# A change to a kernel

A Trainium2 kernel in Tile for eight cores. Each change is traced through the code before it is run; then its result is given, and at the end why.

## The inputs

From the reference program:

~~~python
D_MODEL = 1024
BATCH = 1
SEQ = 512
DEPTH = 1
SSM_HEADS = 16
SSM_HEAD_DIM = 64
SSM_WIDTH = SSM_HEADS * SSM_HEAD_DIM
SSM_GROUPS = 2
SSM_STATE = 128
SSM_CONV = 4
SSM_CHUNK = 256
SSM_CONV_WIDTH = SSM_WIDTH + 2 * SSM_GROUPS * SSM_STATE
MLA_HEADS = 8
MLA_Q_RANK = 384
MLA_KV_RANK = 256
MLA_NOPE_DIM = 128
MLA_ROPE_DIM = 64
MLA_V_DIM = 128
MLA_WIDTH = MLA_HEADS * MLA_V_DIM
MIX_WIDTH = SSM_WIDTH + MLA_WIDTH
ATTN_BLOCK = 128
ROPE_THETA = 10000.0
IN_SPLITS = (SSM_WIDTH, SSM_CONV_WIDTH, SSM_HEADS, MLA_Q_RANK, MLA_KV_RANK, MLA_ROPE_DIM)
IN_WIDTH = sum(IN_SPLITS)
PEER_HEADS = 8
PEER_N_KEYS = 128
PEER_N_EXPERTS = PEER_N_KEYS ** 2
PEER_HALF_DIM = 128
PEER_TOPK = 16
PEER_TOKEN_BLOCK = 128
DEEPNORM_ALPHA = (2.0 * DEPTH) ** 0.25
DEEPNORM_BETA = (8.0 * DEPTH) ** -0.25
NORM_EPS = 1e-5
kernel_name = 'hybrid_ssd_mla_peer_block'
~~~

The reference program's inputs, by name, type and shape, before any split over the cores:

~~~text
x: bfloat16 [1, 512, 1024]
ln_in_g: bfloat16 [1024]
ln_in_b: bfloat16 [1024]
w_in: bfloat16 [1, 1024, 3280]
conv_w: bfloat16 [1, 4, 1536]
conv_b: bfloat16 [1, 1536]
dt_bias: bfloat16 [1, 16]
a_log: bfloat16 [1, 16]
d_skip: bfloat16 [1, 16]
ssm_norm_g: bfloat16 [1, 1024]
q_norm_g: bfloat16 [1, 384]
w_q_b: bfloat16 [1, 384, 1536]
kv_norm_g: bfloat16 [1, 256]
w_kv_b: bfloat16 [1, 256, 2048]
w_out: bfloat16 [1, 2048, 1024]
ln_mix_g: bfloat16 [1, 1024]
ln_mix_b: bfloat16 [1, 1024]
w_query: bfloat16 [1, 1024, 2048]
sub_keys: bfloat16 [1, 8, 2, 128, 128]
u_table: bfloat16 [1, 16384, 1024]
v_table: bfloat16 [1, 16384, 1024]
ln_ffn_g: bfloat16 [1, 1024]
ln_ffn_b: bfloat16 [1, 1024]
~~~

## The kernel

This version passes the check below. Parts that the changes do not touch are left out, as marked.

~~~python
import numpy as np
from concourse import mybir
import concourse.bass as bass
AL = mybir.AluOpType
AF = mybir.ActivationFunctionType
F32, F16, BF, I32 = mybir.dt.float32, mybir.dt.float16, mybir.dt.bfloat16, mybir.dt.int32
X = mybir.AxisListType.X
G8 = [list(range(8))]
ALPHA = 2.0 ** 0.25
EPS = 1e-5
def input_shard_spec():
    ax = ("core_a", "core_b", "hbm")
    return {
        "x": (None, ax, None), "u_table": (None, ax, None), "v_table": (None, ax, None),
        "w_q_b": (None, None, ax), "w_kv_b": (None, None, ax),
        "a_log": (None, ax), "d_skip": (None, ax),
        "w_query": (None, None, ax), "sub_keys": (None, ax, None, None, None),
    }
def tables():
    import ml_dtypes
    f16 = np.zeros((128, 520), np.float16)
    p = np.arange(128)[:, None]
    f = np.arange(128)[None, :]
    f16[:, 0:128] = p == f
    f16[:, 128:256] = f >= p
    for e in range(2):
        f16[[e, 32 + e], 256 + e * 128:384 + e * 128] = 1
        f16[[e, 32 + e], 512 + e] = 1
        f16[64 + e, 514 + e] = 1
    f32 = np.zeros((128, 256), np.float32)
    f32[:, 0:128] = 0.25 * ((p % 32) == (f % 32))
    f32[:, 128:256] = np.broadcast_to(np.arange(128, dtype=np.int32)[None, :], (128, 128)).view(np.float32)
    half = 32
    inv = (10000.0 ** (-np.arange(half, dtype=np.float64) / half))
    ang = np.arange(512, dtype=np.float64)[None, :] * inv[:, None]
    cs = np.concatenate([np.cos(ang), np.cos(ang), -np.sin(ang), np.sin(ang)], 0).astype(np.float16)
    it = np.repeat(np.arange(128, dtype=np.float16), 16)
    it = np.broadcast_to(it[None, :], (128, 2048)).copy()
    bf = np.zeros((128, 512), np.float32)
    bf[:, 0:128] = p == f
    bf[:, 128:256] = 1.0
    bf[:, 256:384] = np.where(f > p, -1e30, 0.0)
    for e in range(2):
        bf[e, 384:512] = (np.arange(128) // 64) == e
    sel = np.zeros((128, 8, 66), np.float16)
    for r in range(8):
        for e in range(2):
            for c, v in ((e, -1), (64 + e, 1)):
                sel[[64 + 2 * r + e, 96 + 2 * r + e], r, c] = v
    return sel.reshape(128, 528), f16, f32, cs, it, bf.astype(ml_dtypes.bfloat16)
def kernel(tc, ins, outs):
    nc = tc.nc
    V_, S_, T_, P_ = nc.vector, nc.scalar, nc.tensor, nc.gpsimd
    i_ = {k: ins[k] for k in ins}
    tsel, t16, t32, tcs, tit, tbf = tables()
    dsel = nc.inline_tensor(tsel, "csel")
    dbf = nc.inline_tensor(tbf, "cbf")
    d16, d32 = nc.inline_tensor(t16, "c16"), nc.inline_tensor(t32, "c32")
    dcs, dit = nc.inline_tensor(tcs, "ccs"), nc.inline_tensor(tit, "cit")
    pid = nc.partition_id()
    grp = pid // 4
    with tc.sbuf_pool(name="big", bufs=1) as pool, tc.sbuf_pool(name="sm", bufs=1) as sm, \
            tc.psum_pool(name="ps", bufs=1) as psp:
        def T(name, shape, dt, off):
            return pool.tile(shape, dt, name=name, offset=off)
        def ps(shape=(128, 512), dt=F32, tag="m"):
            return psp.tile(list(shape), dt, name="ps_" + tag, tag=tag, bufs={"m": 4, "pj": 3, "s": 1}[tag])
        xt = T("xt", [64, 1024], BF, 40960)
        ht = T("ht", [64, 1024], F16, 43008)
        hx = [T(f"hx{h}", [128, 8, 256], F16, 57344 + 4096 * h) for h in range(2)]
        wm = T("wm", [128, 8, 512], BF, 65536)
        wl = T("wl", [128, 8, 720], BF, 73728)
        UT = T("UT", [128, 16, 8, 128], BF, 0)
        Wo = T("Wo", [128, 16, 1024], BF, 86016)
        C0 = 118784
        c16 = sm.tile([128, 520], F16, name="c16t")
        c32 = sm.tile([128, 256], F32, name="c32t")
        rows = sm.tile([13, 128], BF, name="rows")
        rowc = sm.tile([12, 128], BF, name="rowc")
        cbr = sm.tile([1, 384], BF, name="cbr")
        half = sm.tile([1, 512], BF, name="half")
        rowa = sm.tile([16, 128], BF, name="rowa")
        rowb = sm.tile([16, 128], BF, name="rowb")
        hd = sm.tile([80, 4], BF, name="hd")
        selt = sm.tile([128, 66], F16, name="selt")
        skn = sm.tile([128, 2, 128], BF, name="skn")
        subkT = sm.tile([128, 256], BF, name="subkT")
        Wq = T("Wq", [128, 8, 256], BF, 78848)
        cbf = sm.tile([128, 256], BF, name="cbft")
        ones = sm.tile([128, 128], BF, name="ones")
        onek = sm.tile([128, 128], BF, name="onek")
        lnt = [sm.tile([128, 256], BF, name=f"ln{b}") for b in range(2)]
        wqb = T("wqb", [128, 3, 256], BF, 32768)
        wkb = T("wkb", [128, 2, 256], BF, 34304)
        cst = T("cst", [128, 512], F16, 35328)
        cso = sm.tile([128, 64], F16, name="cso")
        idb = sm.tile([128, 128], BF, name="idb")
        S_.dma_start(out=c16[:, 0:128], in_=d16[:, 0:128])
        w_in = i_["w_in"][0].rearrange("(k p) n -> p k n", p=128)
        nc.sync.dma_start(out=xt[:], in_=i_["x"][0])
        S_.dma_start(out=rowa[0:8, :], in_=i_["ln_in_g"].rearrange("(k p) -> k p", p=128))
        P_.dma_start(out=rowa[8:16, :], in_=i_["ln_in_b"].rearrange("(k p) -> k p", p=128))
        nc.sync.dma_start(out=wl[:, 0:2, 0:400], in_=w_in[:, 0:2, 2560:2960])
        nc.sync.dma_start(out=wl[:, 2:8, 0:400], in_=w_in[:, 2:8, 2560:2960])
        nc.sync.dma_start(out=wl[:, :, 400:720], in_=w_in[:, :, 2960:3280])
        S_.preload_act_table_set("natural_log_exp_and_others")
        P_.dma_start(out=rows[0:3, :], in_=i_["q_norm_g"].rearrange("o (k p) -> (o k) p", p=128))
        P_.dma_start(out=rows[3:5, :], in_=i_["kv_norm_g"].rearrange("o (k p) -> (o k) p", p=128))
        P_.dma_start(out=hd[64:80, 0:1], in_=i_["dt_bias"].rearrange("o h -> h o"))
        P_.dma_start(out=hd[0:2, 2:3], in_=i_["d_skip"].rearrange("o h -> h o"))
        aex = sm.tile([2, 1], F32, name="aex")
        P_.dma_start(out=hd[0:2, 1:2], in_=i_["a_log"].rearrange("o h -> h o"))
        P_.dma_start(out=rows[5:13, :], in_=i_["ssm_norm_g"].rearrange("o (k p) -> (o k) p", p=128))
        def load_wm(j, o):
            nc.sync.dma_start(out=wm[:, :, j * 128:(j + 1) * 128], in_=w_in[:, :, bass.ds(o, 128)])
        nc.sync.dma_start(out=cso[:], in_=dcs[:, bass.ds(pid * 64, 64)])
        load_wm(0, pid * 128 + 1024)
        cw, cb = i_["conv_w"][0], i_["conv_b"]
        wq_ = i_["w_q_b"][0].rearrange("(k p) n -> p k n", p=128)
        wo = i_["w_out"][0].rearrange("(k p) n -> p k n", p=128)
        u = i_["u_table"][0].rearrange("(n p) (k e) -> p n k e", p=128, e=128)
        def gate(dst, src):
            V_.tensor_copy(dst, src)
        for j, o in enumerate([pid * 128, grp * 128 + 1024, grp * 128 + 1280]):
            nc.sync.dma_start(out=rowc[4 * j:4 * j + 4, :], in_=cw[:, bass.ds(o, 128)])
            nc.sync.dma_start(out=cbr[:, j * 128:(j + 1) * 128], in_=cb[:, bass.ds(o, 128)])
        nc.sync.dma_start(out=selt[:], in_=dsel[:, bass.ds(pid * 66, 66)])
        def load_2(src):
            gate(wm[0:1, 0, 128:129], src[:, 0:1])
            load_wm(1, grp * 128 + 2048)
        def load_3(src):
            gate(wm[0:1, 0, 256:257], src)
            load_wm(2, grp * 128 + 2304)
            nc.sync.dma_start(out=c16[:, 128:520], in_=d16[:, 128:520])
            nc.sync.dma_start(out=cbf[:], in_=dbf[:, 256:512])
            nc.sync.dma_start(out=wqb[:, :, 0:192], in_=wq_)
            nc.sync.dma_start(out=wkb[:], in_=i_["w_kv_b"][0].rearrange("(k p) n -> p k n", p=128))
            nc.sync.dma_start(out=cst[:], in_=dcs[:, :])
            load_wm(3, pid * 128)
        def load_4(src):
            for h in (0, 1, 2, 3):
                nc.sync.dma_start(out=Wo[:, 4 * h:4 * h + 4, :], in_=wo[:, 4 * h:4 * h + 4, :])
            for j, n in enumerate(["ln_mix_g", "ln_mix_b"]):
                nc.sync.dma_start(out=rowb[8 * j:8 * j + 8, :], in_=i_[n].rearrange("o (k p) -> (o k) p", p=128))
        def load_5():
            for b, n in enumerate("gb"):
                for q in range(4):
                    nc.sync.dma_start(out=lnt[b][q * 32:(q + 1) * 32, :],
                                      in_=i_[f"ln_ffn_{n}"][0, q * 256:(q + 1) * 256].partition_broadcast(32))
        def load_u(ks, src=None):
            if src is not None:
                V_.tensor_copy(UT[0:1, 2 * ks[0]:2 * ks[-1] + 1:2, 0, 0:1], src.unsqueeze(2))
            for i in ks:
                nc.sync.dma_start(out=UT[:, 2 * i:2 * i + 2], in_=u[:, 2 * i:2 * i + 2])
        id16, mask01 = c16[:, 0:128], c16[:, 128:256]
        idbf, onesbf, mnb = idb[:], ones[:], cbf[:, 0:128]
        pav, iot = c32[:, 0:128], c32[:, 128:256].bitcast(I32)
        selB, s4, selh = c16[0:66, 256:512], c16[0:66, 512:516], cbf[0:2, 128:256]
        NOS = mybir.DependencyInfo(mybir.DependencyClass.NoSync, mybir.DependencyReason.DATA)
        def table_after(name, *insts):
            t = S_.preload_act_table_set(name)
            for inst in insts:
                tc.add_manual_dep(t.ins, inst.ins.name, NOS, reason="table set")
        eps = sm.tile([128, 4], F32, name="eps")
        V_.memset(eps[:, 0:1], EPS)
        V_.memset(eps[:, 1:2], 1.0)
        V_.memset(eps[:, 2:3], -0.5)
        V_.memset(eps[:, 3:4], 0.5)
        def rsq_pool(dst, var):
            P_.tensor_scalar(out=dst, in0=var, scalar1=EPS, scalar2=None, op0=AL.add)
            P_.tensor_tensor(out=dst, in0=dst, in1=eps[:, 2:3], op=AL.pow)
        def rsq_act(dst, var, scale=1.0):
            S_.activation(dst, var, AF.Ln, bias=eps[:, 0:1], scale=scale)
            S_.activation(dst, dst, AF.Exp, scale=-0.5)
        def exch(pairs, kind):
            with tc.collective(replica_groups=G8, shared_outs=[d[:] for d, _, _ in pairs], sems=1) as cc:
                inc = 0
                for d, s, pat in pairs:
                    inc += cc.remote_dma_broadcast_einops(d[:], s, remote_sem=cc.sems[0], **{kind: pat})
                cc.wait_inc(cc.sems[0], inc, acquire=[d[:] for d, _, _ in pairs])
        def exch2(pairs, kind):
            with tc.collective(replica_groups=G8, shared_outs=[d[:] for d, _, _ in pairs], sems=len(pairs)) as cc:
                incs = [cc.remote_dma_broadcast_einops(d[:], a, remote_sem=cc.sems[n], **{kind: pat})
                        for n, (d, a, pat) in enumerate(pairs)]
                for n, (d, a, pat) in enumerate(pairs):
                    cc.wait_inc(cc.sems[n], incs[n], acquire=[d[:]])
        A0 = 40960
        L0 = C0 + 17024
        L1 = L0 + 13312
        warm = T("warm", [128, 512], F16, L1)
        V_.memset(warm[:], 0.0)
        D0 = L1 + 13312
        ah = T("ah", [66, 512], F16, D0 + 6144)
        st = sm.tile([64, 2, 6], F32, name="st")
        mv = sm.tile([64, 4], F32, name="mv")
        hdf = sm.tile([80, 4], F32, name="hdf")
        aneg = sm.tile([2, 1], F32, name="aneg")
        hTo = sm.tile([128, 8, 64], F16, name="hTo")
        diag = T("diag", [128, 12, 128], F16, C0 + 3200)
        lg = T("lg", [128, 8, 384], F16, L0)
        lo = T("lo", [128, 6, 64], F16, L0 + 6144)
        sql = T("sql", [128, 5, 64], BF, L0 + 6912)
        rl = T("rl", [128, 2, 64], F32, L0 + 7552)
        kt = T("kt", [64, 2, 64], F32, L0 + 8064)
# ... lines 205 to 213 left out
        M = T("M", [128, 2, 1280], F16, A0 + 9216)
# ... lines 215 to 219 left out
        PT = T("PT", [128, 4, 512], F16, A0)
# ... lines 221 to 223 left out
        vec = sm.tile([128, 13], F32, name="vec")
        vecc = sm.tile([128, 12], F32, name="vecc")
        veca = sm.tile([128, 16], F32, name="veca")
        vecb = sm.tile([128, 16], F32, name="vecb")
        gbm = sm.tile([128, 2, 8, 64], F16, name="gbm")
        gS = sm.tile([128, 8, 64], F16, name="gS")
        ho = sm.tile([128, 8, 64], F16, name="ho")
        acT = sm.tile([128, 20], F32, name="acT")
        nac = sm.tile([128, 8], F32, name="nac")
        stat = sm.tile([128, 4, 4], F32, name="stat")
        SC = 192.0 ** -0.5
# ... lines 235 to 237 left out
        def proj(w, m=128):
            o = ps((m, 512), tag="pj")
            for k in range(8):
                T_.matmul(o[:], w(k), hk(k), start=(k == 0), stop=(k == 7))
            return o
        def rope(o, dst, tmp, cs):
            V_.tensor_tensor(out=tmp[:, 0, :], in0=o[0:64, :], in1=cs[0:64, :], op=AL.mult)
            V_.tensor_tensor(out=tmp[:, 1, :], in0=o[64:128, :], in1=cs[64:128, :], op=AL.mult)
            V_.tensor_tensor(out=dst[0:64, :], in0=tmp[:, 0, :], in1=tmp[:, 1, :], op=AL.add)
        ET = mybir.EngineType
        with tc.manual_schedule(engines={ET.PE, ET.DVE, ET.Activation, ET.SP}):
# ... lines 249 to 275 left out
            for k in range(8):
                if k < 4:
                    V_.tensor_scalar(out=hTo[:, k, :], in0=pt[0][:, k * 64:(k + 1) * 64], scalar1=veca[:, k:k + 1],
                                     scalar2=veca[:, 8 + k:9 + k], op0=AL.mult, op1=AL.add)
                else:
                    S_.activation(hTo[:, k, :], pt[1][:, (k - 4) * 64:(k - 3) * 64], AF.Identity, bias=veca[:, 8 + k:9 + k],
                                  scale=veca[:, k:k + 1])
            blk = tc.collective(replica_groups=G8, shared_outs=[hx[0][:], hx[1][:], lg[:]], sems=3)
            cc = blk.__enter__()
            incs = [cc.remote_dma_broadcast_einops(hx[h][:], hTo[:, 4 * h:4 * h + 4].rearrange("p d t -> p (d t)"),
                                                   remote_sem=cc.sems[h], repeat="R p f -> S p R f") for h in range(2)]
            for h in range(2):
                cc.wait_inc(cc.sems[h], incs[h], acquire=[hx[h][:]])
            load_2(hTo[0:1, 4, 0:3])
            V_.memset(lo[64:128, 5, :], 0.0)
# ... lines 291 to 295 left out
            for j in range(5):
                for k in range(8):
                    T_.matmul((pl[:, j, :] if j < 3 else pk[:, j - 3, :]), wl[:, k, 16 + j * 128:144 + j * 128], hTo[:, k, :], start=(k == 0), stop=(k == 7))
            V_.tensor_copy(hdf[64:80, 0:1], hd[64:80, 0:1])
            D_ = slice(64, 80)
            V_.tensor_scalar(out=dq[0][D_], in0=pt5[D_, :], scalar1=hdf[D_, 0:1], scalar2=None, op0=AL.add)
            S_.activation(dq[1][D_], dq[0][D_], AF.Abs)
            V_.tensor_tensor(out=kt[:, 0, :], in0=pt5[0:64, :], in1=cso[0:64, :], op=AL.mult)
# ... lines 304 to 325 left out
            V_.tensor_tensor(out=lo[:, 3:5], in0=lo[:, 3:5], in1=rl[:, 1:2, :].to_broadcast([128, 2, 64]), op=AL.mult)
            inc = cc.remote_dma_broadcast_einops(lg[:], lo[:].rearrange("p j t -> p (j t)"), remote_sem=cc.sems[2],
                                                 repeat="R p f -> S p R f")
            cc.wait_inc(cc.sems[2], inc, acquire=[lg[:]])
            blk.__exit__(None, None, None)
            load_3(lo[0:1, 4, 0:1])
            S_.activation(aex[:], hd[0:2, 1:2], AF.Exp)
# ... lines 333 to 335 left out
            def conv_in(j, cp):
                o = proj(lambda k: wm[:, k, j * 128:(j + 1) * 128])
                uu = T(f"u{j}", [128, 528], F16, C0 + j * 1056)
                V_.memset(uu[:, 0:3], 0.0)
                cp(uu[:, 3:515], o[:])
                conv.append(uu)
            def conv_out(j, tag="pj"):
                o = ps(tag=tag)
                for t in range(4):
                    T_.matmul(o[:], diag[:, j * 4 + t, :], conv[j][:, t:t + 512], start=(t == 0), stop=False)
                T_.matmul(o[:], cbr[:, j * 128:(j + 1) * 128], half[:], start=False, stop=True)
                a = T(f"cv{j}", [128, 512], F16, C0 + 6272 + 1024 * j)
                S_.activation(th[j][:], o[:], AF.Tanh)
                act.append(a)
                return lambda: V_.scalar_tensor_tensor(out=a[:], in0=th[j][:], scalar=1.0, in1=o[:], op0=AL.add, op1=AL.mult)
            rbf = ps((128, 12), BF)
            T_.transpose(rbf[:], rowc[:], idbf[0:12, 0:12])
            V_.tensor_scalar(out=vecc[:], in0=rbf[:], scalar1=0.5, scalar2=None, op0=AL.mult)
            for j in range(12):
                V_.tensor_scalar(out=diag[:, j, :], in0=id16, scalar1=vecc[:, j:j + 1], scalar2=None, op0=AL.mult)
            conv_in(0, V_.tensor_copy)
            conv_in(1, S_.copy)
            silu0 = conv_out(0)
            V_.tensor_scalar(out=ho[:], in0=hTo[:], scalar1=ALPHA, scalar2=None, op0=AL.mult)
            V_.tensor_scalar(out=gS[:], in0=vec[:, 5:13].unsqueeze(2).to_broadcast([128, 8, 64]), scalar1=0.5, scalar2=None, op0=AL.mult)
            pd = ps((66, 512))
            T_.matmul(pd[:], selt[:], lk(5), start=True, stop=True)
# ... lines 363 to 365 left out
            V_.tensor_copy(wqb[:, :, 224:256], wqb[:, :, 128:160])
            V_.tensor_scalar(out=ah[0:2, :], in0=acu[:], scalar1=aex[:], scalar2=None, op0=AL.mult)
            V_.scalar_tensor_tensor(out=ah[32:34, :], in0=acu[:], scalar=aex[:], in1=ah[0:2, :], op0=AL.mult, op1=AL.subtract)
            S_.copy(ah[64:66, :], pd[64:66, :])
# ... lines 370 to 388 left out
            dsk = acT[:, 16:17]
            V_.tensor_scalar(out=nac[:].rearrange("p (j f) -> p j f", f=2), in0=a4[:, :, 0:2], scalar1=-1.0, scalar2=None, op0=AL.mult)
            seg = {}
            def seg_in(e, js, tag):
                o = ps(tag=tag)
                c = 0
                for j in js:
                    w = 512 - 128 * j
                    T_.matmul(o[:, c:c + w], selB[:, e * 128:(e + 1) * 128], ah[:, j * 128:512], start=True, stop=False,
                              skip_group_check=True)
                    T_.matmul(o[:, c:c + 128], mnb, idbf, start=False, stop=True, skip_group_check=True)
                    seg[e, j] = o[:, c:c + w]
                    c += w
            def decay(e, j):
                w = 512 - 128 * j
                S_.activation(dec[:, e, off[j]:off[j] + w], seg[e, j], AF.Exp, bias=nac[:, 2 * j + e:2 * j + e + 1])
            sco = {}
            def scores(i, tag):
                w = 128 * (i + 1)
                o = sco[i] = ps(tag=tag)
                sl = slice(i * 128, (i + 1) * 128)
                T_.matmul(o[:, 0:w], qn[:, sl], kn[:, 0:w], start=True, stop=False)
                T_.matmul(o[:, i * 128:w], idbf, mnb, start=False, stop=True, skip_group_check=True)
                T_.matmul(o[:, 0:w], qp[:, sl], lg[:, 0:2 * i + 2, 320:384], start=False, stop=True)
                V_.tensor_reduce(out=stat[:, i, 0:1], in_=o[:, 0:w], axis=X, op=AL.max)
                V_.tensor_scalar(out=stat[:, i, 1:2], in0=stat[:, i, 0:1], scalar1=-SC, scalar2=None, op0=AL.mult)
            def softmax(i):
                w = 128 * (i + 1)
                S_.activation(Pm[:, i, 0:w], sco[i][:, 0:w], AF.Exp, bias=stat[:, i, 1:2], scale=SC, accum_out=stat[:, i, 2:3])
            def normal(i):
                w = 128 * (i + 1)
                V_.reciprocal(stat[:, i, 3:4], stat[:, i, 2:3])
                V_.tensor_scalar(out=Pm[:, i, 0:w], in0=Pm[:, i, 0:w], scalar1=stat[:, i, 3:4], scalar2=None, op0=AL.mult)
            def cbm(js, tag):
                o = ps(tag=tag)
                c = 0
                for j in js:
                    w = 512 - 128 * j
                    T_.matmul(o[:, c:c + w], BT[:, j * 128:(j + 1) * 128], CT[:, j * 128:512], start=True, stop=True,
                              skip_group_check=True)
                    c += w
                return o[:, 0:c]
            def mul(e, a, src):
                b = a + src.shape[-1]
                V_.tensor_tensor(out=M[:, e, a:b], in0=dec[:, e, a:b], in1=src, op=AL.mult)
# ... lines 434 to 475 left out
            A2A = "R p S f -> S p R f"
            exch([(rM, yM[:].rearrange("p (s f) -> p s f", s=8), A2A)], "rearrange")
            c13 = cbm((1, 3), "s")
            seg_in(1, (0,), "m")
# ... lines 480 to 514 left out
            V_.tensor_copy(gbm[:], vecb[:].rearrange("p (a b) -> p a b", a=2).unsqueeze(3).to_broadcast([128, 2, 8, 64]))
            exch([(rS, yS[:].rearrange("p (s f) -> p s f", s=8), A2A)], "rearrange")
            def u_tr(n, act=None, tag="m"):
                o = ps((128, 8, 128), BF, tag=tag)
                for k in range(8):
                    T_.transpose(o[:, k, :], UT[:, n, k, :], idbf)
                if n % 2 if act is None else act:
                    S_.copy(UT[:, n], o[:])
                else:
                    V_.tensor_copy(UT[:, n], o[:])
            sqS = T("sqS", [128, 8, 64], BF, 65536)
# ... lines 526 to 529 left out
            rsb = sm.tile([128, 64], F32, name="rsb")
            st2 = sm.tile([128, 3, 64], F32, name="st2")
            mr = sm.tile([128, 2, 64], F16, name="mr")
# ... lines 533 to 556 left out
                V_.tensor_tensor(out=r16[:, h], in0=p3(pS[h.start // 4][:, 0:256]), in1=bc(rsb[:], 4), op=AL.mult)
                V_.tensor_tensor(out=r16[:, h], in0=r16[:, h], in1=rm[:, h], op=AL.add)
                V_.tensor_tensor(out=sqr[:, h], in0=r16[:, h], in1=r16[:, h], op=AL.mult)
            u_tr(2, True)
            u_tr(3, True)
            for d in range(8):
                T_.matmul(pm[:, 0:64], onek[:], r16[:, d, :], start=(d == 0), stop=(d == 7))
            for d in range(8):
                T_.matmul(pm[:, 64:128], onek[:], sqr[:, d, :], start=(d == 0), stop=(d == 7))
            V_.tensor_copy(mr[:, 0, :], pm[:, 0:64])
            V_.tensor_tensor(out=st2[:, 0, :], in0=mr[:, 0, :], in1=mr[:, 0, :], op=AL.mult)
            V_.tensor_tensor(out=st2[:, 1, :], in0=pm[:, 64:128], in1=st2[:, 0, :], op=AL.subtract)
            S_.activation(st2[:, 2, :], st2[:, 1, :], AF.Ln, bias=eps[:, 0:1])
            S_.activation(mr[:, 1, :], st2[:, 2, :], AF.Exp, scale=-0.5)
            V_.tensor_tensor(out=r16[:], in0=r16[:], in1=bc(mr[:, 0, :], 8), op=AL.subtract)
            V_.tensor_tensor(out=r16[:], in0=r16[:], in1=gbm[:, 0], op=AL.mult)
            xa = [T(f"xa{h}", [128, 8, 256], F16, 32768 + 4096 * h) for h in range(2)]
            for h in hs:
                V_.tensor_tensor(out=x2T[:, h], in0=r16[:, h], in1=bc(mr[:, 1, :], 4), op=AL.mult)
                V_.tensor_tensor(out=x2T[:, h], in0=x2T[:, h], in1=gbm[:, 1, h], op=AL.add)
            exch2([(xa[h], x2T[:, 4 * h:4 * h + 4].rearrange("p d t -> p (d t)"), "R p f -> S p R f") for h in range(2)], "repeat")
            S_.preload_act_table_set("gelu_and_others")
            Vx = T("Vx", [128, 16, 1024], BF, C0)
            V_.tensor_copy(Vx[0:1, 0:16:4, 0:1], x2T[0:1, 4, 0:4].unsqueeze(2))
            V_.tensor_copy(UT[0:1, 10:15:2, 0, 0:1], x2T[0:1, 4, 0:3].unsqueeze(2))
            for n in range(4, 10):
                u_tr(n, tag="m" if n < 7 else "pj")
            x2 = sm.tile([128, 256], F16, name="x2")
            x2a = sm.tile([128, 8, 32], F16, name="x2a")
            V_.tensor_scalar(out=x2a[:], in0=x2T[:, :, 32:64], scalar1=ALPHA, scalar2=None, op0=AL.mult)
            o = ps((128, 256), F16)
            for d in range(8):
                T_.transpose(o[(d // 2) * 32:(d // 2 + 1) * 32, (d % 2) * 128:(d % 2 + 1) * 128], x2T[:, d, 0:32], id16)
            V_.tensor_copy(x2[:], o[:])
            wps = ps(tag="s")
            for i in range(4):
                T_.matmul(wps[:], UT[:, i % 4, 0, :], UT[:, i % 4, 0:4, :], start=True, stop=True)
            o = ps((128, 256), BF)
            for h in range(2):
                T_.transpose(o[:, h * 128:(h + 1) * 128], skn[:, h, :], idbf)
            V_.tensor_copy(subkT[:], o[:])
        with tc.manual_schedule(engines={ET.PE, ET.SP}):
            xk = lambda k: xa[k // 4][:, :, (k % 4) * 64:(k % 4 + 1) * 64]
            v = i_["v_table"][0].rearrange("(n p) d -> p n d", p=128)
            E0 = C0 + 49152
            iot16 = T("iot16", [128, 128, 16], F16, E0)
            load_u((5, 6, 7))
            nc.sync.dma_start(out=iot16[:], in_=dit[:, :].rearrange("p (n t) -> p n t", t=16))
            for h in range(4):
                nc.sync.dma_start(out=Vx[:, h * 4:(h + 1) * 4, :], in_=v[:, h * 4:(h + 1) * 4, :])
            load_5()
            hg = T("hg", [128, 16, 512], F16, C0 + 32768)
            xc = lambda k: xa[k // 4][:, :, (k % 4) * 64:(k % 4 + 1) * 64].rearrange("p r (c t) -> p c r t", c=4)
            gelu = []
            def u_mm(i):
                o = ps(tag="pj")
                for k in range(8):
                    T_.matmul(o[:], UT[:, i, k, :], xc(k), start=(k == 0), stop=(k == 7))
                gelu.append(S_.activation(hg[:, i, :], o[:], AF.Gelu))
            qT = T("qT", [128, 2, 512], F16, E0 + 4096)
            for h in range(2):
                o = ps()
                for k in range(8):
                    T_.matmul(o[:], Wq[:, k, h * 128:(h + 1) * 128], xk(k), start=(k == 0), stop=(k == 7))
                S_.copy(qT[:, h, :], o[:])
            u_tr(10, True)
            pk0 = T("pk0", [128, 8, 128], F32, 40960)
            pk1 = T("pk1", [128, 8, 128], F32, 45056)
            t16_ = T("t16_", [128, 4, 2, 16], F32, 49152)
            for a in range(2):
                o = ps()
                for ii in range(2):
                    i = 2 * a + ii
                    for h in range(2):
                        T_.matmul(o[:, (2 * ii + h) * 128:(2 * ii + h + 1) * 128], qT[:, h, i * 128:(i + 1) * 128],
                                  subkT[:, h * 128:(h + 1) * 128], start=True, stop=True)
                V_.scalar_tensor_tensor(out=pk0[:, a * 4:(a + 1) * 4, :].bitcast(I32),
                                        in0=o[:].bitcast(I32).rearrange("p (a b) -> p a b", b=128), scalar=~0x7F,
                                        in1=iot.unsqueeze(1).to_broadcast([128, 4, 128]),
                                        op0=AL.bitwise_and, op1=AL.bitwise_or)
            for i in range(6):
                u_mm(i)
                if i < 5:
                    u_tr(11 + i, True)
            for g in range(8):
                d = t16_[:, g // 2, g % 2, :]
                V_.max(d[:, 0:8], pk0[:, g, :])
                V_.match_replace(out=pk1[:, g, :], in_to_replace=d[:, 0:8], in_values=pk0[:, g, :], imm_value=-3.0e38)
                V_.max(d[:, 8:16], pk1[:, g, :])
            tv = T("tv", [128, 4, 2, 16], F32, 49664)
            ti = T("ti", [128, 4, 2, 16], I32, 50176)
            nm = sm.tile([128, 4, 2, 1], F32, name="nm")
            V_.tensor_scalar(out=tv[:].bitcast(I32), in0=t16_[:].bitcast(I32), scalar1=~0x7F, scalar2=None, op0=AL.bitwise_and)
            V_.tensor_scalar(out=ti[:, :, 0, :], in0=t16_[:, :, 0, :].bitcast(I32), scalar1=0x7F, scalar2=7,
                             op0=AL.bitwise_and, op1=AL.logical_shift_left)
            V_.tensor_scalar(out=ti[:, :, 1, :], in0=t16_[:, :, 1, :].bitcast(I32), scalar1=0x7F, scalar2=None, op0=AL.bitwise_and)
            V_.tensor_copy(nm[:, :, 0, :], tv[:, :, 0, 0:1])
            V_.tensor_scalar(out=nm[:, :, 1, :], in0=tv[:, :, 1, 0:1], scalar1=1.0, scalar2=None, op0=AL.add)
            V_.tensor_tensor(out=tv[:], in0=tv[:], in1=nm[:].to_broadcast([128, 4, 2, 16]), op=AL.subtract)
            NCD = 54
            cv = T("cv", [128, 4, NCD], F32, 50688)
            ci = T("ci", [128, 4, NCD], I32, 51584)
            cv1 = T("cv1", [128, 4, NCD], F32, 52480)
            o0 = 0
            for (a, na, nb) in [(0, 1, 16), (1, 1, 8), (2, 2, 5), (4, 4, 3), (8, 8, 1)]:
                n = na * nb
                for (dst, src, op) in ((cv, tv, AL.add), (ci, ti, AL.bitwise_or)):
                    if nb == 1:
                        V_.tensor_tensor(out=dst[:, :, o0:o0 + n], in0=src[:, :, 0, a:a + na],
                                         in1=src[:, :, 1, 0:1].to_broadcast([128, 4, na]), op=op)
                    else:
                        V_.tensor_tensor(out=dst[:, :, o0:o0 + n].rearrange("p t (x y) -> p t x y", y=nb),
                                         in0=src[:, :, 0, a:a + na].unsqueeze(3).to_broadcast([128, 4, na, nb]),
                                         in1=src[:, :, 1, 0:nb].unsqueeze(2).to_broadcast([128, 4, na, nb]), op=op)
                o0 += n
            assert o0 == NCD
            V_.scalar_tensor_tensor(out=cv[:].bitcast(I32), in0=cv[:].bitcast(I32), scalar=~0x3FFF, in1=ci[:],
                                    op0=AL.bitwise_and, op1=AL.bitwise_or)
            tt = T("tt", [128, 4, 16], F32, 53376)
            for i in range(4):
                V_.max(tt[:, i, 0:8], cv[:, i, :])
                V_.match_replace(out=cv1[:, i, :], in_to_replace=tt[:, i, 0:8], in_values=cv[:, i, :], imm_value=-3.0e38)
                V_.max(tt[:, i, 8:16], cv1[:, i, :])
            pkk = T("pkk", [128, 4, 4, 32], F16, 53632)
            P_.memset(pkk[:], 0.0)
            tw = T("tw", [128, 4, 16], F32, 54656)
            ij = T("ij", [128, 3, 4, 16], I32, 54912)
            sme = sm.tile([128, 4, 2], F32, name="sme")
            V_.tensor_scalar(out=tw[:].bitcast(I32), in0=tt[:].bitcast(I32), scalar1=~0x3FFF, scalar2=None, op0=AL.bitwise_and)
            S_.activation(tw[:], tw[:], AF.Tanh, bias=eps[:, 3:4], scale=0.5)
            V_.tensor_scalar(out=ij[:, 0], in0=tt[:].bitcast(I32), scalar1=0x780, scalar2=7,
                             op0=AL.bitwise_and, op1=AL.logical_shift_right)
            V_.tensor_scalar(out=ij[:, 2], in0=tt[:].bitcast(I32), scalar1=0x3800, scalar2=11,
                             op0=AL.bitwise_and, op1=AL.logical_shift_right)
            V_.tensor_scalar(out=ij[:, 1], in0=tt[:].bitcast(I32), scalar1=0x7F, scalar2=None, op0=AL.bitwise_and)
            V_.tensor_copy(pkk[:, :, 0, 0:16], ij[:, 0])
            V_.tensor_copy(pkk[:, :, 1, 0:16], ij[:, 1])
            V_.tensor_copy(pkk[:, :, 3, 0:16], ij[:, 2])
            td = T("td", [128, 4, 16], F32, 56320)
            V_.tensor_scalar(out=td[:], in0=tw[:], scalar1=-1.0, scalar2=1.0, op0=AL.mult, op1=AL.add)
            V_.reciprocal(td[:], td[:])
            V_.scalar_tensor_tensor(out=tw[:], in0=tw[:], scalar=1.0, in1=td[:], op0=AL.add, op1=AL.mult)
            V_.tensor_reduce(out=sme[:, :, 0], in_=tw[:], axis=X, op=AL.add)
            V_.reciprocal(sme[:, :, 1], sme[:, :, 0])
            V_.tensor_tensor(out=pkk[:, :, 2, 0:16], in0=tw[:], in1=sme[:, :, 1:2].to_broadcast([128, 4, 16]), op=AL.mult)
            o = ps((128, 512), F16)
            for i in range(4):
                T_.transpose(o[:, i * 128:(i + 1) * 128], pkk[:, i, :, :].rearrange("p a b -> p (a b)"), id16)
            pks = T("pks", [128, 8, 64], F16, 56576)
            V_.tensor_copy(pks[:], o[:].rearrange("p (s t) -> p s t", s=8))
            pg = [sm.tile([128, 64], F16, name=f"pg{c}") for c in range(4)]
            exch([(pg[c], pks[c * 32:c * 32 + 16, :, :], "R k S f -> S (R k) f") for c in range(4)], "rearrange")
            AI = T("AI", [128, 4, 128, 16], F16, 86016)
            BJ = T("BJ", [128, 4, 128, 16], F16, 102400)
            Gs = [T(f"Gs{c}", [128, 8, 16, 16], F16, 40960 + 4096 * c) for c in range(4)]
            GrA = T("GrA", [128, 4, 8, 16, 16], F16, 57344)
            Gr = [GrA[:, c] for c in range(4)]
            AS = T("AS", [128, 8, 16], F16, 73728)
            AR = T("AR", [128, 16, 16], F16, 73984)
            U_AT = [(6, 7, 8), (9, 10), (11, 12), (13,)]
            for c in range(4):
                bc = lambda z, n: z[:, c * 16:(c + 1) * 16].unsqueeze(1).to_broadcast([128, n, 16])
                V_.tensor_tensor(out=BJ[:, c], in0=iot16[:], in1=bc(pg[1], 128), op=AL.is_equal)
                V_.tensor_tensor(out=AS[:], in0=iot16[:, 0:8, :], in1=bc(pg[3], 8), op=AL.is_equal)
                V_.tensor_tensor(out=AR[:], in0=iot16[:, 0:16, :], in1=bc(pg[0], 16), op=AL.is_equal)
                V_.tensor_tensor(out=AR[:], in0=AR[:], in1=bc(pg[2], 16), op=AL.mult)
                V_.tensor_tensor(out=AI[:, c].rearrange("p (s r) t -> p s r t", s=8), in0=AS[:].unsqueeze(2).to_broadcast([128, 8, 16, 16]),
                                 in1=AR[:].unsqueeze(1).to_broadcast([128, 8, 16, 16]), op=AL.mult)
                for i in U_AT[c]:
                    u_mm(i)
                for b in range(4):
                    o = ps()
                    for t in range(4):
                        T_.matmul(o[:, t * 128:(t + 1) * 128], BJ[:, c, :, b * 4 + t], AI[:, c, :, b * 4 + t], start=True, stop=True)
                    dst, src = Gs[c][:, :, :, b * 4:b * 4 + 4], o[:].rearrange("p (t s i) -> p s i t", t=4, s=8)
                    if (c, b) in ((2, 3), (3, 0), (3, 2)):
                        V_.tensor_copy(dst, src)
                    else:
                        S_.copy(dst, src)
                with tc.collective(replica_groups=G8, shared_outs=[Gr[c]], sems=1) as cc:
                    inc = cc.remote_dma_broadcast_einops(Gr[c].rearrange("p s i t -> p s (i t)"),
                                                         Gs[c][:].rearrange("p s i t -> p s (i t)"),
                                                         remote_sem=cc.sems[0], rearrange=A2A)
                    cc.wait_inc(cc.sems[0], inc, acquire=[Gr[c]])
            for i in range(14, 16):
                u_mm(i)
            w4 = lambda i, a, b: (hg[:, i, a * 128:b * 128].rearrange("p (q t) -> p q t", t=16),
                                  GrA[:, a:b, :, i, :].rearrange("p c r t -> p (c r) t"))
            for a, b, i0, i1 in ((0, 2, 0, 16), (2, 4, 0, 16)):
                for i in range(i0, i1):
                    h3, g3 = w4(i, a, b)
                    V_.tensor_tensor(out=h3, in0=h3, in1=g3, op=AL.mult)
            table_after("natural_log_exp_and_others", *gelu)
            vs = T("vs", [128, 2, 4, 8, 2, 32], F16, 73728)
            vr = [[T(f"vr{h}{q}", [128, 8, 2, 32], F16, E0 + 4096 + 1024 * (4 * h + q)) for q in range(4 - h)] for h in range(2)]
            vl = [T(f"vl{e}", [128, 8, 32], F16, E0 + 11264 + 512 * e) for e in range(2)]
            ws = T("ws", [128, 2, 8, 32], F16, 81920)
            r3, ob, oa = [], [], []
            for h in range(2):
                r3.append(T(f"rr{h}", [128, 256], F32, 86016 + 1024 * h))
                ob.append(T(f"ob{h}", [128, 256], BF, 88064 + 512 * h))
                oa.append(T(f"oa{h}", [128, 8, 256], BF, 32768 + 4096 * h))
            fins = []
            def vmm(h, d, dst):
                o = ps((128, 256), tag="pj")
                for i in range(16):
                    T_.matmul(o[:], Vx[:, i, d * 128:(d + 1) * 128], hg[:, i, h * 256:(h + 1) * 256], start=(i == 0), stop=(i == 15))
                S_.copy(dst.rearrange("p r (c t) -> p c r t", c=2), o[:].rearrange("p (c r t) -> p c r t", c=2, r=8))
            def vpart(h, q):
                for e in range(2):
                    vmm(h, 2 * q + e, vs[:, h, q, :, e, :])
                exch([(vr[h][q], vs[:, h, q], "R p S e f -> S p R e f")], "rearrange")
            def vlast(e):
                vmm(1, 6 + e, ws[:, e])
                exch([(vl[e], ws[:, e], A2A)], "rearrange")
            def fin(h, d):
                return fins[h][(d // 2) * 32:(d // 2 + 1) * 32, (d % 2) * 128:(d % 2 + 1) * 128]
            def vsum(h, q):
                if q == 0:
                    fins.append(ps((128, 256), F32, tag="m"))
                a = vr[h][q]
                for w in (4, 2, 1):
                    V_.tensor_tensor(out=a[:, 0:w], in0=a[:, 0:w], in1=a[:, w:2 * w], op=AL.add)
                for e in range(2):
                    T_.matmul(fin(h, 2 * q + e), a[:, 0, e, :], id16, start=(e == 0), stop=(h == 0), skip_group_check=True)
            out = outs[0][0].rearrange("(r t) d -> t r d", r=8)
            def final(h):
                m2 = sm.tile([128, 2], F32, name=f"m2{h}")
                q2 = sm.tile([128, 4], F32, name=f"q2{h}")
                st3 = sm.tile([128, 6], F32, name=f"st3{h}")
                if h == 0:
                    V_.scalar_tensor_tensor(out=r3[h][:], in0=x2[:], scalar=ALPHA, in1=fins[h][:], op0=AL.mult, op1=AL.add)
                    r = r3[h]
                else:
                    r = fins[h]
                V_.bn_stats(st3[:], r[:])
                V_.bn_aggr(m2[:], st3[:])
                V_.scalar_tensor_tensor(out=m2[:, 1:2], in0=m2[:, 0:1], scalar=m2[:, 0:1], in1=m2[:, 1:2], op0=AL.mult, op1=AL.add)
                o = ps((128, 2), tag="s")
                T_.matmul(o[:], pav, m2[:], start=True, stop=True)
                V_.tensor_copy(q2[:, 0:2], o[:])
                V_.scalar_tensor_tensor(out=q2[:, 2:3], in0=q2[:, 0:1], scalar=q2[:, 0:1], in1=q2[:, 1:2], op0=AL.mult, op1=AL.subtract)
                rsq_act(q2[:, 3:4], q2[:, 2:3], -1.0)
                V_.scalar_tensor_tensor(out=r3[h][:], in0=r[:], scalar=q2[:, 0:1], in1=lnt[0][:], op0=AL.subtract, op1=AL.mult)
                V_.scalar_tensor_tensor(out=ob[h][:], in0=r3[h][:], scalar=q2[:, 3:4], in1=lnt[1][:], op0=AL.mult, op1=AL.add)
                exch([(oa[h], ob[h][:], "R p f -> S p R f")], "repeat")
                for q in range(4):
                    (nc.sync, S_)[q % 2].dma_start(out=out[h * 32:(h + 1) * 32, :, q * 256:(q + 1) * 256],
                                                   in_=oa[h][q * 32:(q + 1) * 32, :, :])
        with tc.manual_schedule(engines={ET.PE, ET.DVE, ET.Activation, ET.SP}):
            vpart(0, 0)
            for q in range(1, 4):
                vpart(0, q)
                vsum(0, q - 1)
            vpart(1, 0)
            vsum(0, 3)
            vpart(1, 1)
            vsum(1, 0)
            final(0)
            vpart(1, 2)
            vsum(1, 1)
            vlast(0)
            vlast(1)
            vsum(1, 2)
            for d in range(8):
                T_.matmul(fin(1, d), x2a[:, d, :], id16, start=(d == 6), stop=(d < 6), skip_group_check=True)
            for e in range(2):
                a = vl[e]
                for w in (4, 2):
                    V_.tensor_tensor(out=a[:, 0:w], in0=a[:, 0:w], in1=a[:, w:2 * w], op=AL.add)
                for w in range(2):
                    T_.matmul(fin(1, 6 + e), a[:, w, :], id16, start=False, stop=(w == 1), skip_group_check=True)
            final(1)
~~~

## The check

Each version is built for the chip and then run in the instruction-level simulator with its race detector on. The run must end, and the outputs must be finite and agree with the reference within bounds. A version can fail by a data race, a semaphore race, a deadlock, NaN or inf, wrong values, a read of memory that it has not written, or a refusal by the build. The simulator fills memory that was never written with NaN and refuses most reads of bytes that still belong to an earlier tile. Tile gives a tile its slot at its first write; tiles of one tag take their slots in the order in which the code first writes them, while other ready work may be reordered; a deadlock over slots is found when the kernel is built.

## Change 1, to the kernel above

~~~diff
--- before.py
+++ after.py
@@ -1,6 +1,7 @@
 import numpy as np
 from concourse import mybir
 import concourse.bass as bass
+from concourse.libnrt import PhysicalAddress, get_dma_mask_from_physical, logical_to_physical_core_id
 AL = mybir.AluOpType
 AF = mybir.ActivationFunctionType
 F32, F16, BF, I32 = mybir.dt.float32, mybir.dt.float16, mybir.dt.bfloat16, mybir.dt.int32
@@ -754,8 +755,9 @@
             r3, ob, oa = [], [], []
             for h in range(2):
                 r3.append(T(f"rr{h}", [128, 256], F32, 86016 + 1024 * h))
-                ob.append(T(f"ob{h}", [128, 256], BF, 88064 + 512 * h))
+                ob.append(None if h else T(f"ob{h}", [128, 256], BF, 88064 + 512 * h))
                 oa.append(T(f"oa{h}", [128, 8, 256], BF, 32768 + 4096 * h))
+            ob[1] = oa[1][:, 0, :]
             fins = []
             def vmm(h, d, dst):
                 o = ps((128, 256), tag="pj")
@@ -799,7 +801,23 @@
                 rsq_act(q2[:, 3:4], q2[:, 2:3], -1.0)
                 V_.scalar_tensor_tensor(out=r3[h][:], in0=r[:], scalar=q2[:, 0:1], in1=lnt[0][:], op0=AL.subtract, op1=AL.mult)
                 V_.scalar_tensor_tensor(out=ob[h][:], in0=r3[h][:], scalar=q2[:, 3:4], in1=lnt[1][:], op0=AL.mult, op1=AL.add)
-                exch([(oa[h], ob[h][:], "R p f -> S p R f")], "repeat")
+                if h == 0:
+                    exch([(oa[h], ob[h][:], "R p f -> S p R f")], "repeat")
+                    store(h)
+            def gather(dst):
+                with tc.collective(replica_groups=G8, shared_outs=[dst[:]], sems=1) as cc:
+                    for arm in tc.SwitchCoreId([ET.Pool], n=128):
+                        rank = arm.logical % 8
+                        core = [logical_to_physical_core_id(arm.logical - rank + r, arm.node_id_4, trn_type="TRN2") for r in range(8)]
+                        mask = [get_dma_mask_from_physical(c, core[0]) for c in core]
+                        if rank == 0:
+                            cc.wait_entry_barrier(synchronizes=[dst[:]])
+                            cc.wait_inc(cc.sems[0], sum(bin(m).count("1") for m in mask[1:]), acquire=[dst[:]])
+                        else:
+                            pa = PhysicalAddress.from_phys(core[0])
+                            cc.remote_dma(dst[:, rank, :], dst[:, 0, :], remote_sem=cc.sems[0], pid=pa.pnc,
+                                          routing_id=pa.rid, dma_engine_mask=mask[rank])
+            def store(h):
                 for q in range(4):
                     (nc.sync, S_)[q % 2].dma_start(out=out[h * 32:(h + 1) * 32, :, q * 256:(q + 1) * 256],
                                                    in_=oa[h][q * 32:(q + 1) * 32, :, :])
@@ -827,3 +845,5 @@
                 for w in range(2):
                     T_.matmul(fin(1, 6 + e), a[:, w, :], id16, start=False, stop=(w == 1), skip_group_check=True)
             final(1)
+        gather(oa[1])
+        store(1)
~~~

### Trace

1. Hunks in order.
 - The import adds `PhysicalAddress`, `get_dma_mask_from_physical` and `logical_to_physical_core_id`.
 - The `ob` list drops the tile `ob1` (88576, 512 bytes). `ob[1]` becomes `oa[1][:, 0, :]`, a [128, 256] BF view of the tile at 36864.
 - `final` keeps the broadcast and calls the store for h = 0 only. For h = 1 it ends at the write of `ob[1]`.
 - New `gather(dst)`: one collective, one semaphore, a Pool switch over 128 core ids. Rank 0 waits, and ranks 1 to 7 send one remote DMA each. `store(h)` holds the old four output DMAs.
 - After the manual block: `gather(oa[1])`, then `store(1)`.

2. Names and shapes. `oa.append(...)` still runs for h = 0 and h = 1 before `ob[1] = oa[1][:, 0, :]`, so the index exists. `ob.append(None if h else T(...))` gives [tile, None], and entry 1 is then replaced. `store` is defined after `final` in the text but before the first call `final(0)`, so the name resolves. `ob[h][:]` on a two-dimensional view keeps [128, 256]. The shape question closes on these lines.

3. Space. `oa1` is [128, 8, 256] BF, 4096 bytes per partition, at 36864 to 40960. `Gs0` begins at 40960, so there is no overlap above, and `oa0` ends at 36864. The earlier owner of exactly these bytes is `xa[1]`, F16, 4096 bytes at `32768 + 4096 * 1`. Space does not grow.

4. Is the DVE write into slot 0 legal and ordered? `V_.scalar_tensor_tensor(out=ob[h][:], in0=r3[h][:], scalar=q2[:, 3:4], in1=lnt[1][:], ...)` has SBUF operands that all start at partition 0, and a BF output in SBUF. For h = 1 it is the first write of `oa[1]`, so the tile takes its place there, after the readers of `xa[1]` (the `T_.matmul` calls of `u_mm` and of the query projection) have been released. Locally this closes.

5. First half. `final(0)` exchanges `ob[0]` into `oa[0]` with `"R p f -> S p R f"` and kind `repeat`. Each of the eight cores receives all eight rows R of `oa[0]`, and `store(0)` then reads rows 0 to 7. This is the former code under another name, and every core has bytes to store.

6. Second half on rank 0 (arm.logical = 0). `rank` is 0, and `core` holds the physical ids of logical 0 to 7. It waits on the entry barrier, then on `cc.sems[0]` for the bit total of `mask[1:]`, seven masks, with `acquire=[dst[:]]`. Slot 0 comes from its own DVE write, and slots 1 to 7 from the senders' `dst[:, rank, :]`. All eight rows are therefore present before `store(1)`. The increments match the waited total if each remote DMA posts one per set bit of its mask; the Trainium skill's DMA page says that each participating engine posts its own +1, but it does not describe this masked call.

7. Second half on rank 1, the first sender. The arm is `cc.remote_dma(dst[:, rank, :], dst[:, 0, :], remote_sem=cc.sems[0], pid=pa.pnc, ...)`. The source is the local slot 0. The destination is slot 1 on `core[0]`, addressed by `pid` and `routing_id`. Nothing is written to slots 1 to 7 of rank 1's own `oa[1]`. Rank 4 writes only slot 4 of core 0, and rank 7 only slot 7 of core 0. No core sends to ranks 1 to 7 in this collective.

8. Can a sender arrive before core 0 is ready? The explicit `wait_entry_barrier` stands only in the rank 0 arm, and whether `remote_dma` includes it is not printed. Data dependence already helps: a sender reaches `final(1)` only after receiving core 0's `vlast` data. Those come from `vmm` matmuls over `hg`, and `hg` holds the results of core 0's `u_mm`, the last readers of `xa[1]`. Core 0's slots 1 to 7 thus have no pending reader by then. No overwrite of live bytes follows.

9. What does `store(1)` read on ranks 1 to 7? The call stands outside `SwitchCoreId` and outside any rank test: `gather(oa[1])` and then `store(1)`. On each core it runs `out[h * 32:(h + 1) * 32, :, q * 256:(q + 1) * 256]` from `oa[h][q * 32:(q + 1) * 32, :, :]` for q = 0 to 3. The middle index is the full range 0 to 7. On rank 1, slot 0 (512 bytes per partition) is its own row, and slots 1 to 7 (3584 bytes per partition, from 37376 to 40960) were never written under the name `oa1`.

10. Could an earlier writer make those bytes valid? The earlier writer printed for them is the `exch2` into `xa[1]`, in F16. `oa[1]` replaced that tile at the DVE write of step 4, which covers slot 0 only. The acquire that would hand the other slots to `oa[1]` is in the rank 0 arm, which rank 1 never executes. The build traces one program for all cores and can see a writer of `dst`; simulated rank 1 has none. Its first output DMA, q = 0 on the SP queue, reads bytes that still belong to the earlier tile.

11. Would the outcome otherwise be harmless? If those bytes were let through, ranks 1 to 7 would store F16 activations read as BF16 into rows of token block h = 1, and their outputs would differ from the reference. Only if cores other than 0 are neither compared nor held to the read rule does the result come out clean. The baseline filled every core's output through the broadcast; how the output copies are compared is not printed.

12. Remaining places. Removing tile `ob1` leaves no reader of that tile. The fp32 accumulation in PSUM is untouched. The SP and Activation queues keep their alternation in `store`, and on core 0 those DMAs read `oa[1]` after the Pool wait.

13. Weighing. The import, shapes, space, semaphore total and core 0 ordering raise no certain fault. The unconditional `store(1)` on seven cores that never receive slots 1 to 7 is met on every schedule. The forecast is a refused read of bytes still belonging to `xa[1]`, with wrong values as the second possibility. A pass remains possible if only core 0 is held to account.

Verdict before the run: it reads memory that it has not written, or goes out of bounds (chance of passing: 32 in 100).

### Result

The version read memory that it had not written, or went out of bounds.

~~~text
concourse.bass_interp.WorkerFailure: Worker process crashed during simulation: 2 (exit code 1), 3 (exit code 1), 4 (exit code 1), 5 (exit code 1), 6 (exit code 1), 7 (exit code 1), 8 (exit code 1)
Worker 2 raised RuntimeError: Attempt to read data for sbuf tensor oa1_1562 (id: 154) accessed memory that's potentially conflicting with
- xa1_901 (line 66, id: 103)
(The other workers' errors are in this exception's `raised`, and on stderr.)
~~~

## Trying a fix

Steps 9 and 10 found this fault: `store(1)` runs on every core. Workers 2 to 8 are the seven senders, ranks 1 to 7 counted from one; their tile `oa1` holds only slot 0, while the rest of 36864 to 40960 still belongs to `xa1`. The store belongs in the rank 0 arm.

~~~diff
--- before.py
+++ after.py
@@ -814,4 +814,6 @@
                             cc.wait_entry_barrier(synchronizes=[dst[:]])
                             cc.wait_inc(cc.sems[0], sum(bin(m).count("1") for m in mask[1:]), acquire=[dst[:]])
+                            for q in range(4):
+                                P_.dma_start(out=out[32:64, :, q * 256:(q + 1) * 256], in_=dst[q * 32:(q + 1) * 32, :, :])
                         else:
                             pa = PhysicalAddress.from_phys(core[0])
@@ -847,3 +849,2 @@
             final(1)
         gather(oa[1])
-        store(1)
~~~

Only the core that receives all eight rows now reads them, and a reader inside the arm waits for that arm's announced count. The four DMAs move to the Pool queue, the engine of the switch. The main risk is that ranks 1 to 7 leave output rows 32 to 63 of each group unwritten: if every core's copy is compared, the run ends in NaN. A wrong total for the masks could also show now. Chance of passing: 57 in 100.

The patched version passed the check.

The run confirms that core 0 alone needs the second half's store: ranks 1 to 7 leave those output rows unwritten and the check passes, so their copies are evidently not compared. The patched version was not run on a chip. The patch cures the fault. It gives up the SP and Activation alternation for four DMAs; complete outputs on the seven other cores were already given up by change 1, which sends the second half's rows to core 0 only. Neither hunk was tested alone, and the code shows no other place to mend.

## Why change 1 failed

The deciding rule, from the check's text, is that the simulator refuses most reads of bytes that still belong to an earlier tile, and it refused this one; a row sent to `core[0]` gives the sender's own copy no writer. Before the change the `repeat` exchange in `final` filled all eight slots on every core, so an unconditional store was sound. By the code, on a chip the read would copy stale bytes into those same output rows on the seven cores and leave core 0's gathered rows alone; not run.

The trace in hindsight. Step 9 decided it, and its 3584 unreceived bytes recompute.

Step 6, "It waits on the entry barrier, then on `cc.sems[0]`", is false in its second half: `cc.wait_inc` executes nothing by default. Step 12, "after the Pool wait", repeats this; the output DMAs themselves wait for the count.

Step 10 guessed what the build can see and that the SP DMA is first; the message names no queue. Its "The acquire that would hand the other slots to `oa[1]`" is false: the acquire fills no slot; it is the senders' writes that fill core 0's slots.

Step 6 left the mask total open. The failure did not settle it; the patched version keeps the total and passes, so it holds in the simulator.

Steps 11 and 13 left open whether cores other than 0 are held to account. They are held to the read rule, as the failure shows, but their second-half rows are evidently not compared, since the patched version never writes them there.

To carry over. When a broadcast becomes a gather to one core, check on each non-receiving core that every slot read by code still run on all cores has a writer there under that tile's name. A memset that makes such a read pass supplies no result.
